# A change to a kernel

A Trainium2 kernel in raw Bass. Each change is traced through the code before it is run; then its result is given, and at the end why.

## The inputs

From the reference program:

~~~python
D_MODEL = 1024
BATCH = 1
SEQ = 256
DEPTH = 2
HEAD_DIM = 64
N_MIXERS = 2
DSW_GROUPS = ((128, 1), (512, 4), (2048, 16))
DSW_N_GROUPS = len(DSW_GROUPS)
DSW_HEADS_PER_GROUP = D_MODEL // (2 * HEAD_DIM)
DSW_HEADS = DSW_N_GROUPS * DSW_HEADS_PER_GROUP
DSW_OUT_WIDTH = DSW_HEADS_PER_GROUP * HEAD_DIM
MOBA_HEADS = D_MODEL // HEAD_DIM
MOBA_BLOCK = 256
MOBA_TOPK = 3
MOBA_Q_CHUNK = 32
D_FF = 4 * D_MODEL
REL_BUCKETS = 32
REL_MAX_DISTANCE = 2048
BIAS_HEADS = max(DSW_HEADS, MOBA_HEADS)
N_A_LAYERS = (DEPTH + 1) // 2
N_B_LAYERS = DEPTH // 2
EPS = 1e-6
NEG = -1e30
SCALE = HEAD_DIM ** -0.5
CTX_LEN = 256
GRID_W = 64
ROPE_THETA = 10000.0
QBLK = 128
A_HEADS = (D_MODEL // 2) // HEAD_DIM
A_KV_HEADS = A_HEADS // 4
A_WIDTH = A_HEADS * HEAD_DIM
B_WIDTH = D_MODEL - A_WIDTH
CONV_WIDTH = 31
AB_IN = A_WIDTH + 2 * A_KV_HEADS * HEAD_DIM + 2 * B_WIDTH
C_HEADS = (D_MODEL // 2) // HEAD_DIM
C_KV_HEADS = C_HEADS // 4
C_WIDTH = C_HEADS * HEAD_DIM
WINDOW = 128
def setup_inputs(seed=0):
    out = dict(first_inputs(seed))
    for name, value in second_inputs(seed + 1).items():
        if name != "x":
            out[name + "_2"] = value
    return out
def setup_inputs(seed=0):
    import zlib
    import numpy as np
    out = dict(_drawn_inputs(seed))
    spreads = {}
    factors = {'norm_mix': 4.647,
     'norm_ffn': 3.232,
     'a_q_gain': 8.0,
     'a_k_gain': 8.0,
     'b_q_gain': 8.0,
     'b_k_gain': 8.0,
     'ctx_2': 3.723,
     'mod_b_2': 2.802,
     'ln1_g_2': 8.0,
     'ln2_g_2': 5.759,
     'q_norm_a_2': 8.0,
     'k_norm_a_2': 8.0,
     'conv_b_2': 8.0,
     'conv_ln_g_2': 8.0,
     'conv_ln_b_2': 8.0,
     'q_norm_c_2': 8.0,
     'k_norm_c_2': 22.826,
     'sink_c_2': 8.0,
     'pool_scale_2': 8.0,
     'rt_grp_b_2': 8.0,
     'rt_exp_b_2': 8.0}
    for name, (base, spread) in spreads.items():
        noise = np.random.default_rng([zlib.crc32(name.encode()), seed]).standard_normal(out[name].shape)
        drawn = base * np.exp(spread * noise) if base else spread * noise
        out[name] = jnp.asarray(drawn.astype(out[name].dtype))
    for name, factor in factors.items():
        out[name] = (out[name] * factor).astype(out[name].dtype)
    return out
~~~

## The kernel

This version passes the check below. Parts that the changes do not touch are left out, as marked.

~~~python
from contextlib import ExitStack
import numpy as np
import concourse.bass as bass
from concourse import mybir
def Record(**fields):
    return type("Record", (), fields)
F32, I32, U32 = mybir.dt.float32, mybir.dt.int32, mybir.dt.uint32
ALU, ACT, AX = mybir.AluOpType, mybir.ActivationFunctionType, mybir.AxisListType.X
P = 128
D = 1024
KD = D // P
SEQ = CTX = 256
HD = 64
# ... lines 14 to 16 left out
BANK = 512
# ... lines 18 to 20 left out
A_HEADS, B_HEADS = NG * GH, 16
BUCKETS, MAX_DIST = 32, 2048
TOEP = 384
# ... lines 24 to 29 left out
EG, EPG = 4, 8
NE = EG * EPG
CAP = 64
# ... lines 33 to 52 left out
def shape_constants():
# ... lines 54 to 57 left out
    parts["slot"] = np.tile(np.arange(CAP), (P, 1))
# ... lines 59 to 61 left out
    parts["first"] = np.tile(EG - np.arange(EG), (P, 1))
# ... lines 63 to 121 left out
    def tiles(self, n, trips=1):
# ... lines 123 to 140 left out
def build(nc, ins, out):
    ctx = ExitStack()
    with ctx:
# ... lines 144 to 148 left out
        def sems(stage, names):
            return Record(**{n: sem(f"{stage}_{n}") for n in names.split()})
# ... lines 151 to 163 left out
        xn = sb("xn", [P, 2, D])
# ... lines 165 to 177 left out
        PS = ctx.enter_context(nc.psum_tensor("PS", [P, 8, BANK], F32))
# ... lines 179 to 181 left out
        ident = C("ident")
        def area(off, *shape):
            n = int(np.prod(shape))
            assert off + n <= ARENA, (off, n)
            a = arena[:, off:off + n]
            if len(shape) == 2:
                return a.rearrange("p (a b) -> p a b", a=shape[0])
            if len(shape) == 3:
                return a.rearrange("p (a b c) -> p a b c", a=shape[0], b=shape[1])
            return a
        XT = area(0, KD, SEQ + CTX)
# ... lines 193 to 199 left out
        bias_a = dram("bias_a", (A_HEADS, P, SEQ))
        bias_b = dram("bias_b", (B_HEADS, P, SEQ))
# ... lines 202 to 231 left out
        def use(tile, i=0):
            return i * tile.per + tile.first
        def tile_full(eng, tile, i=0):
            eng.wait_ge(full[tile.slot], (use(tile, i) + 1) * 16)
        def tile_used(eng, tile, i=0):
            eng.wait_ge(used[tile.slot], use(tile, i) + 1)
# ... lines 238 to 241 left out
        s_diag, s_brow, s_bsb, s_bd = sem("diag_loaded"), sem("bias_rows"), sem("bias_rows_ready"), sem("bias_stored")
        def norm_stage(src, dst, gain, shift, ready, bank=0, col=0, spare=None):
# ... lines 244 to 252 left out
        def at(eng, *events):
            for s, v in events:
                eng.wait_ge(s, v)
# ... lines 256 to 270 left out
        def act_norm_sums(act, n, tiles=(0, 1)):
# ... lines 272 to 293 left out
        def dve_norm(dve, n, between=None):
# ... lines 295 to 298 left out
        def norm_out(eng, n, half):
            for k in range(4 * half, 4 * half + 4):
                if k % 2 == 0:
                    eng.wait_ge(n.s.turned, n.b.turned + k // 2 + 1)
                src, dst = PS[:, n.bank + k // 2, (k % 2) * SEQ:(k % 2 + 1) * SEQ], n.dst[:, k, :]
                g, b = n.gain[:, k:k + 1], None if n.shift is None else n.shift[:, k:k + 1]
                if half == 0:
                    if b is None:
                        eng.activation(dst, src, ACT.Copy, scale=g).then_inc(n.s.out, 1)
                    else:
                        eng.activation(dst, src, ACT.Identity, scale=g, bias=b).then_inc(n.s.out, 1)
                elif b is None:
                    eng.tensor_scalar(dst, src, g, None, ALU.mult).then_inc(n.s.out, 1)
                else:
                    eng.tensor_scalar(dst, src, g, b, ALU.mult, ALU.add).then_inc(n.s.out, 1)
        def qkv_stage(src, units, normed, squares, rotated=None, hold=False):
# ... lines 315 to 341 left out
        def heads(n, dst, gain=None, rope=None, dup=1):
            return Record(n=n, dst=dst, gain=gain, rope=rope, dup=dup, pairs=n * dup // 2)
        def pe_qkv(pe, q, between=None):
# ... lines 345 to 369 left out
        def act_qkv(act, q):
            waiting = []
            for u, w in enumerate(q.units):
                at(act, w.done)
                if w.v is not None:
                    n = w.width - w.v_src
                    act.copy(w.v, PS[:, u % 4, w.v_src:w.v_src + n]).then_inc(q.s.value, 1)
# ... lines 377 to 390 left out
        def act_heads_out(act, q, w):
            act.wait_ge(q.s.turned, q.b.turned + w.n + 1)
            src = PS[:, 4 + w.n % 4, 0:w.qk.pairs * P].rearrange("p (a b) -> p a b", a=w.qk.pairs)
            if w.qk.gain is None:
                act.copy(w.qk.dst, src).then_inc(q.s.out, 1)
            else:
                act.activation(w.qk.dst, src, ACT.Copy, scale=w.qk.gain).then_inc(q.s.out, 1)
        def stat(i, n):
            return small[:, 16 + (i * 2 + n % 2) * 8:24 + (i * 2 + n % 2) * 8]
        def dve_qkv(dve, q, between=None):
            own = own_steps(dve)
            for u, w in enumerate(q.units):
# ... lines 403 to 417 left out
                dst = q.normed[:, w.n % 3, 0:h * w.qk.dup * HD].rearrange("p (h c d) -> p h c d", c=w.qk.dup, d=HD)
# ... lines 419 to 441 left out
        def paired_attention(steps, ready, probs, turned, turned_bank, score_bank, score_bufs, out_bank, biased=True,
                             sinks=None):
# ... lines 444 to 459 left out
        def pe_pairs(pe, a, between=None):
            s, b0, n = a.s, a.b, len(a.steps)
            at(pe, *a.ready)
            for i in range(n + 2):
                if i < n:
                    if i >= a.score_bufs:
                        at(pe, a.read[i - a.score_bufs])
                    for u, col, lhs, rhs in a.steps[i].scores:
                        w = rhs.shape[-1]
                        bank = a.score_bank(i, u) + col // BANK
                        mm = pe.matmul(PS[:, bank, col % BANK:col % BANK + w], lhs, rhs, start=True, stop=True)
                    mm.then_inc(s.scores, 1)
                if between:
                    between(2 * i)
                j = i - 2
                if j >= 0:
                    pe.wait_ge(s.copied, b0.copied + a.copies_to[j + 1])
                    if j:
                        pe.wait_ge(s.out, b0.out + j)
                    blocks = a.steps[j].width // P
                    for m in range(blocks):
                        for u in range(2):
                            col = (u * blocks + m) * P
                            mm = pe.matmul(PS[u * HD:(u + 1) * HD, a.out_bank, 0:P], a.steps[j].values[u][m],
                                           a.probsT[j % len(a.probsT)][:, col:col + P],
                                           start=(m == 0), stop=(m == blocks - 1))
                    mm.then_inc(s.values, 1)
                j = i - 1
                if 0 <= j < n:
                    blocks = a.steps[j].width // P
                    for m in range(2 * blocks):
                        u = m // blocks
                        if m % blocks == 0:
                            pe.wait_ge(s.normed, b0.normed + 2 * j + u + 1)
                        bank = m // 4
                        if m % 4 == 0:
                            last = a.turned_free(j, bank)
                            if last:
                                pe.wait_ge(s.copied, b0.copied + last)
                        mm = pe.transpose(PS[:, a.turned_bank(j) + bank, (m % 4) * P:(m % 4 + 1) * P],
                                          a.probs(j, u)[:, (m % blocks) * P:(m % blocks + 1) * P], ident)
                        if m % 4 == 3 or m == 2 * blocks - 1:
                            mm.then_inc(s.turned, 1)
                if between:
                    between(2 * i + 1)
        def pair_scores(a, i, u):
            bank = a.score_bank(i, u)
            return PS[:, bank:bank + 2, :].rearrange("p a b -> p (a b)")[:, 0:a.steps[i].width]
        def act_pairs(act, a, between=None):
            s, b0, n = a.s, a.b, len(a.steps)
            for i in range(n + 1):
                if i < n:
                    for u in range(2):
# ... lines 513 to 516 left out
                        else:
                            act.wait_ge(s.top, b0.top + i + 1)
                            if i >= 2:
                                act.wait_ge(s.turned, b0.turned + a.copies_to[i - 1])
# ... lines 521 to 529 left out
                if j >= 0:
                    if j >= len(a.probsT):
                        act.wait_ge(s.values, b0.values + j - len(a.probsT) + 1)
                    for c in range(a.copies[j]):
                        act.wait_ge(s.turned, b0.turned + a.copies_to[j] + c + 1)
                        cols = slice(c * BANK, min((c + 1) * BANK, 2 * a.steps[j].width))
                        act.copy(a.probsT[j % len(a.probsT)][:, cols],
                                 PS[:, a.turned_bank(j) + c, 0:cols.stop - cols.start]).then_inc(s.copied, 1)
        def dve_pairs(dve, a, between=None):
            s, b0, n, own = a.s, a.b, len(a.steps), own_steps(dve)
            def biased_tops(i):
                st = a.steps[i]
                at(dve, *st.bias_ready)
                if i >= 2:
                    dve.wait_ge(s.turned, b0.turned + a.copies_to[i - 1])
# ... lines 545 to 555 left out
            def plain_tops(i):
                bank = a.score_bank(i, 0)
                own(dve.tensor_reduce(pair_col(0, i), PS[:, bank:bank + 2, 0:a.steps[i].width], AX, ALU.max))
                own.wait()
                dve.tensor_scalar(pair_col(3, i), pair_col(0, i), -SCALE, None, ALU.mult).then_inc(s.top, 1)
            for i in range(n + 2):
# ... lines 562 to 564 left out
                if between:
                    between(i)
# ... lines 567 to 570 left out
                if i < n:
# ... lines 572 to 574 left out
                        own(dve.tensor_tensor(pair_col(1, i), pair_col(1, i), pair_col(3, i), ALU.add))
                        own.wait()
                    own(dve.reciprocal(pair_col(2, i), pair_col(1, i)))
                    own.wait()
# ... lines 579 to 585 stand in the diff
            products = 0
            for u, w in enumerate(units):
                if all(later.tile is not w.tile for later in units[u + 1:]):
                    w.done = (used[w.tile.slot], w.tile.first + 1)
# ... lines 590 to 607 stand in the diff
            w = x.units[u]
# ... lines 609 to 615 stand in the diff
        def dve_proj(dve, x, units=None):
            for u, w in enumerate(x.units):
                if units is not None and u not in units:
# ... lines 619 to 625 stand in the diff
                    src = gated
                dve.tensor_tensor(w.res, w.res, src, ALU.add).then_inc(x.s.added, 1)
        def ffn_stage(l, tiles, ready):
            two, pairs = 2 * FF_TILES, MOD_N // 2
            s, b = shared("mlp", w1=FF_TILES, relu=two, hidden=two, added=4, mod_step=2 * pairs * MOD_STEPS,
                          mod_sum=pairs, mod_row=pairs, mod_bias=32 * pairs, mod_out=32 * pairs)
            return Record(l=l, t=tiles, ready=ready, s=s, b=b, done=[(s.added, b.added + 4)],
# ... lines 633 to 635 left out
        macc = (modacc[:, :, :], xn[:, :, :].rearrange("p a (b c) -> p (a b) c", c=BANK))
        def pe_ffn(pe, f, tail=None):
            s, b0 = f.s, f.b
            def w1(tile, j, i=0):
                tile_full(pe, tile, i)
                for b in range(2):
                    if not isinstance(j, int) or j:
                        pe.wait_ge(s.relu, b0.relu + 2 * j - 1 + b)
                    for c in (2 * b, 2 * b + 1):
                        for k in range(KD):
                            mm = pe.matmul(PS[:, b, (c % 2) * 2 * P:(c % 2 + 1) * 2 * P],
                                           w8(tile)[:, k, c * P:(c + 1) * P], XL[:, k, :],
                                           start=(k == 0), stop=(k == KD - 1))
                    mm.then_inc(used[tile.slot] if b else s.w1, 1)
            def w2(tile, j, half, i=0, first=False, last=False):
# ... lines 651 to 658 left out
                mm.then_inc(used[tile.slot], 1)
# ... lines 660 to 668 left out
            at(pe, *f.ready)
# ... lines 670 to 711 left out
        def dve_ffn(dve, f, rows=None, tail=None):
# ... lines 713 to 718 left out
            def mod_part(r, b, tile, i, ks):
                base = b0.mod_step + (2 * r + b) * MOD_STEPS
                for k in ks:
                    for v in range(2):
# ... lines 723 to 728 left out
                        ins.then_inc(used[tile.slot] if n == MOD_STEPS else s.mod_step, 1)
# ... lines 730 to 755 left out
            for t in range(2):
                for h in range(2):
                    r = hx[:, t, h * BANK:(h + 1) * BANK]
                    dve.tensor_tensor(r, r, PS[:, 4 + 2 * t + h, :], ALU.add).then_inc(s.added, 1)
# ... lines 760 to 772 left out
        QK0, W0 = 2048, 12288
# ... lines 774 to 777 left out
        units = []
        for n in range(9):
            for t in range(2):
                dst = qkT[:, 4 * n:4 * n + 4, t * P:(t + 1) * P] if n < 6 else None
                units.append(unit(T_aqkv[n], t, qk=heads(8, dst, vcol("a_q_gain" if n < 3 else "a_k_gain")) if n < 6
                                  else None, v=v_a[:, t, (n - 6) * BANK:(n - 5) * BANK] if n >= 6 else None))
        q_a = qkv_stage(XL, units, **qkv_bufs)
        def paired_steps(pairs, groups, k_pair0, v, bias_of, ready_of, out):
            steps = []
            for p in range(pairs):
                for t in range(2):
# ... lines 789 to 795 left out
                    steps.append(Record(scores=scores, values=values, width=groups * keys,
# ... lines 797 to 800 left out
        xn_flat = xn[:, :, :].rearrange("p a b -> p (a b)")
        wide = 2 * NG * SEQ
        bias_bufs_a = [x.rearrange("p (u g k) -> p u g k", u=2, g=NG)
                       for x in (xn_flat[:, 0:wide], area(W0 + 4608, wide), area(0, wide))]
        bias_bufs_b = [x.rearrange("p (h k) -> p h k", h=8) for x in (xn_flat, area(0, 8 * SEQ))]
        ot_a = area(11264, 4, SEQ)
        at_a = paired_attention(
            paired_steps(GH // 2, NG, 12, v_a, lambda p, u: bias_bufs_a[p % 3][:, u],
                         lambda p: [(s_bias[p % 3], 32 * (p // 3 + 1))], ot_a),
            q_a.done, lambda i, u: area(W0 + 1536 * (i % 2) + 768 * u, 768)[:, 0:NG * P * (i % 2 + 1)],
            [area(W0 + 3072, wide)], lambda j: 4, lambda i, u: 2 * u, 1, 7)
        at_a.turned_free = lambda j, bank: at_a.copies_to[j - 1] + min(bank + 1, at_a.copies[j - 1]) if j else 0
        pr_a = proj_stage(lambda k: ot_a[:, k, :], [
            Record(tile=T_awo[0], t=t, terms=[(k, w4(T_awo[0])[:, k, h * BANK:(h + 1) * BANK]) for k in range(4)],
# ... lines 815 to 820 left out
        units = []
        for n in range(6):
            for t in range(2):
                dst = qkT[:, 4 * n:4 * n + 4, t * P:(t + 1) * P] if n < 4 else None
                units.append(unit(T_bqkv[n], t, qk=heads(8, dst, vcol("b_q_gain" if n < 2 else "b_k_gain")) if n < 4
                                  else None, v=v_b[:, t, (n - 4) * BANK:(n - 3) * BANK] if n >= 4 else None))
        q_b = qkv_stage(XL, units, **qkv_bufs)
        ot_b = area(8192, 8, SEQ)
        at_b = paired_attention(
            paired_steps(B_HEADS // 2, 1, 8, v_b,
# ... lines 831 to 842 stand in the diff
            pe.wait_ge(m.s.weights, m.b.weights + 64)
            for t in tiles:
                for k in range(KD):
# ... lines 846 to 851 stand in the diff
            return tile.rows if tile.slot is None else w4(tile)
        def mid_ready(eng, tile):
            if tile.slot is None:
# ... lines 855 to 857 left out
        def mid_done(tile):
            return tile.done if tile.slot is None else used[tile.slot]
        def mid_used(eng, tile):
            if tile.slot is None:
                eng.wait_ge(tile.done, tile.done_at)
            else:
# ... lines 864 to 876 stand in the diff
            for t in range(T):
                mm = pe.matmul(PS[:, 5, (t + 1) * NE:(T + 1) * NE].rearrange("p (t e) -> p t e", e=NE), ones,
                               m.picked[:, t:t + 1, :].to_broadcast([P, T - t, NE]), start=False, stop=(t == T - 1))
# ... lines 880 to 888 left out
            at(pe, (s.token_copied, T))
            def turn_x(u, done):
                for k in range(KD):
                    mm = pe.matmul(PS[:, 4 + u, k * CAP:(k + 1) * CAP],
                                   Xg[0:CAP, u, :].rearrange("p (m k) -> p k m", k=KD)[:, k, :],
                                   ident[0:CAP, 0:CAP], start=True, stop=True, is_transpose=k > 0)
                mm.then_inc(done, 1)
            def gate_up(u, gate, up, gate_done, up_done):
                xT = XgT[:, u, :].rearrange("p (k c) -> p k c", k=KD)
                gate, up = columns_of(gate), columns_of(up)
                for k in range(KD):
                    g = pe.matmul(PS[0:CAP, u, :], xT[:, k, :], gate[k], start=(k == 0), stop=(k == KD - 1))
                    if k == KD - 1:
                        g.then_inc(gate_done, 1) if gate_done is not None else None
                    h = pe.matmul(PS[CAP:P, u, :], xT[:, k, :], up[k], start=(k == 0), stop=(k == KD - 1))
                h.then_inc(up_done, 1)
            def turn_h(done):
                for k in range(4):
                    mm = pe.matmul(PS[:, 6, k * CAP:(k + 1) * CAP],
                                   hid[CAP:P, :].rearrange("p (m k) -> p k m", k=4)[:, k, :], ident[CAP:P, CAP:P],
# ... lines 909 to 988 left out
                    down(0, dn, o.down)
                    pe.wait_ge(o.step, i * STEPS + Y_COPIED)
        def combine_order(T):
# ... lines 992 to 1003 stand in the diff
                act.activation(m.gexp[:, t, :], m.logits[:, t, 0:EG], ACT.Exp, bias=m.ngtop[:, t:t + 1],
                               accum_out=m.gsum[:, t:t + 1]).then_inc(s.group_exp, 1)
            act.wait_ge(s.expert_gap, b0.expert_gap + 1)
            act.activation(m.ratio, m.gap, ACT.Exp).then_inc(s.expert_exp, 1)
# ... lines 1008 to 1012 left out
            def x_out(u, done):
                act.copy(XgT[:, u, :], PS[:, 4 + u, :]).then_inc(done, 1)
            def swish_gate(u, done):
                act.activation(swish[CAP:P, :], PS[0:CAP, u, :], ACT.Silu).then_inc(done, 1)
            def y_out(u, done):
                act.copy(Yo[:, u, :], PS[:, 2 + u, :]).then_inc(done, 1)
# ... lines 1019 to 1074 left out
        def dve_moe(dve, m, first=None, after=None):
# ... lines 1076 to 1088 left out
            dve.wait_ge(s.logits, b0.logits + T // 2)
            dve.wait_ge(s.weights, b0.weights + 64)
# ... lines 1091 to 1095 left out
            do(dve.tensor_tensor(m.gmark, m.gmark, over(C("first"), shape, 1), ALU.mult))
# ... lines 1097 to 1108 left out
            dve.tensor_scalar(m.ngtop, m.gtop, -1.0, None, ALU.mult).then_inc(s.group_top, 1)
            dve.tensor_tensor(m.gap, m.etop[:, :, 1], m.etop[:, :, 0], ALU.subtract).then_inc(s.expert_gap, 1)
# ... lines 1111 to 1119 left out
            dve.tensor_tensor(m.slot_hot, over(C("slot"), [P, n, CAP], 1), over(pos, [P, n, CAP], 2),
                              ALU.is_equal).then_inc(s.placed, 1)
# ... lines 1122 to 1134 left out
            def place_overflow():
# ... lines 1136 to 1143 left out
                start, blk, slot = flat(m.start), flat(m.blk), flat(m.slot)
# ... lines 1145 to 1159 left out
                dve.tensor_tensor(m.slot_hot, over(C("slot"), [P, n, CAP], 1), over(slot, [P, n, CAP], 2),
                                  ALU.is_equal).then_inc(s.placed, 1)
# ... lines 1162 to 1168 left out
            def weights():
                dve.wait_ge(s.expert_exp, b0.expert_exp + 1)
                dve.wait_ge(s.group_exp, b0.group_exp + T)
# ... lines 1172 to 1227 left out
            for n, t in enumerate(combine_order(T)):
                res, rows = (hx, cx)[t // 2][:, t % 2, :], fetched[:, n]
# ... lines 1230 to 1233 left out
                dve.tensor_tensor(res, res, rows[:, 1, :], ALU.add).then_inc(s.combined, 1)
                if after:
                    after(n)
        def router_loads(pool, m):
            pool.dma_start(m.rw[:, :, 0:EG], ins["rt_grp_w_2"][m.l].rearrange("(k p) e -> p k e", p=P))\
                .then_inc(m.s.weights, 16)
            pool.dma_start(m.rw[:, :, EG:], ins["rt_exp_w_2"][m.l].rearrange("(k p) e -> p k e", p=P))\
                .then_inc(m.s.weights, 16)
            pool.dma_start(m.rb[:, 0:EG], ins["rt_grp_b_2"][m.l:m.l + 1, :].to_broadcast([P, EG]))\
                .then_inc(m.s.weights, 16)
            pool.dma_start(m.rb[:, EG:], ins["rt_exp_b_2"][m.l:m.l + 1, :].to_broadcast([P, NE]))\
                .then_inc(m.s.weights, 16)
# ... lines 1246 to 1326 left out
        s_mod = sems("mod", "rows turned copied gain")
# ... lines 1328 to 1347 left out
        def grouped_steps(tiles, out, keys_of, bias_of=None):
# ... lines 1349 to 1382 left out
        L.at = second_attention(grouped_steps(4, ot_ab, lambda t: (0, 512) if t < 2 else (SEQ, SEQ + CTX)),
                                L.qc.done + L.q.done + glu_done, 6, biased=False)
# ... lines 1385 to 1389 left out
        L.pr = proj_stage(lambda k: ot_ab[:, k, :] if k < 4 else MT[:, k, :], out_units(T_abo, (2, 3), (0, 1)),
                          L.at.done, temp=area(12288, 2, BANK))
        L.nc2 = norm_stage(cx, XT[:, :, SEQ:SEQ + CTX], gain_of(0, 1, 1), shift_of(0, 1, 1),
                           [(L.pr.s.added, L.pr.b.added + 4)])
        L.nx2 = norm_stage(hx, XT[:, :, 0:SEQ], gain_of(0, 0, 1), shift_of(0, 0, 1), L.pr.done)
        L = second[1]
        L.nc = norm_stage(cx, XT[:, :, SEQ:SEQ + CTX], gain_of(1, 1, 0), shift_of(1, 1, 0), [])
        L.nx = norm_stage(hx, XT[:, :, 0:SEQ], gain_of(1, 0, 0), shift_of(1, 0, 0), [], bank=4, col=8,
                          spare=area(12544, D))
        pooled_in = area(7168, 2, BANK)
        units = attention_units(T_cd[0], T_cd[1], (0, 1), (0, 1, 2, 3), "q_norm_c_2", "k_norm_c_2")
        units += [unit(T_cd[2], t, v=pooled_in[:, t, :]) for t in range(2)]
        L.q = qkv_stage(XT, units, **rope_bufs)
# ... lines 1403 to 1405 left out
        pooled = xn[:, :, :].rearrange("p a b -> p (a b)")[:, 0:4 * SEQ].rearrange("p (a b) -> p a b", a=4)
        MT1 = area(4096, 8, SEQ)
        s_band = sems("band", "loaded table weights sinks")
# ... lines 1409 to 1411 left out
        L.at = second_attention(
            grouped_steps(2, MT1, lambda t: (0, 512), lambda t: band[:, t:t + 1, :]),
            L.q.done + [(s_band.loaded, 16), (s_nsinks, 1)], 7,
            sinks=lambda p, u, sign: sinks[:, (1 - sign) // 2, 2 * p:2 * p + 2][:, u if isinstance(u, slice) else slice(u, u + 1)])
        L.pr = proj_stage(lambda k: MT1[:, k, :], out_units(T_cdo, (0, 1)), L.at.done + [(s_pool.out, 4)])
        L.nx2 = norm_stage(hx, XT[:, :, 0:SEQ], gain_of(1, 0, 1), shift_of(1, 0, 1), L.pr.done)
# ... lines 1418 to 1423 left out
        token_rows = area(6144, 2, D)
# ... lines 1425 to 1427 left out
        spare_pieces = (
            dict(down_a=[(area(0, 4, D), 0)],
                 gate_b=[(modacc[:, :, :], 0), (xn[:, :, :].rearrange("p a (b c) -> p (a b) c", c=BANK), 4)],
                 up_b=[(eighths(16576, 4), 0), (eighths(10240, 4), 4)]),
            dict(gate_a=[(eighths(8192, 4), 0), (eighths(15616, 4), 4)],
                 down_a=[(area(0, 4, D), 0)],
                 gate_b=[(modacc[:, :, :], 0), (xn[:, :, :].rearrange("p a (b c) -> p (a b) c", c=BANK), 4)],
                 up_b=[(eighths(17664, 3), 0), (modbias[:, :].rearrange("p (a b) -> p a b", a=1), 3),
                       (eighths(10240, 4), 4)]))
        def moe_stage(l, tiles, T):
            m = Record(l=l, tiles=tiles, T=T, over=blocks_most(tiles * P) - NE)
# ... lines 1439 to 1445 stand in the diff
                              fetched0=16, fetched1=16, fetched2=8 * (tiles - 2), fetched3=8 * (tiles - 2),
                              weighted=tiles, weights_ready=1, spare_used=3 + l,
                              spare_loaded=16 * sum(len(pieces) for pieces in spare_pieces[l].values()))
# ... lines 1449 to 1452 left out
            for n, part in enumerate([p for p in ("gate_a", "down_a", "gate_b", "up_b") if p in spare_pieces[l]]):
                pieces = spare_pieces[l][part]
                columns = [piece[:, k, :] for piece, _ in pieces for k in range(piece.shape[1])]
                m.spare[part] = Record(slot=None, pieces=pieces, columns=columns, rows=pieces[0][0],
                                       loaded=m.s.spare_loaded, loaded_at=all_loaded,
                                       done=m.s.spare_used, done_at=m.b.spare_used + n + 1)
            m.mid = Record(**{**T.mid, **m.spare})
# ... lines 1460 to 1465 left out
                a = area(col[0], *shape)
                col[0] += size
                return a if dt is None else a.bitcast(dt)
# ... lines 1469 to 1474 stand in the diff
            m.esel, m.gap, m.ratio, m.den, m.wts = take(2, tiles), take(tiles), take(tiles), take(tiles), take(2, tiles)
            m.hot, m.picked, m.hot_token = take(2, tiles, NE), take(tiles + 1, NE), take(2, tiles, NE)
            m.count, m.more = take(NE), take(NE, FULL)
# ... lines 1478 to 1481 left out
            m.blk, m.slot = take(2, tiles), take(2, tiles)
            m.slot_hot, m.over_hot = take(n, CAP), take(n, OVER)
            m.idx, m.row = take(NB, dt=U32), take(NB, dt=U32)
# ... lines 1485 to 1488 left out
        moes = [moe_stage(0, 4, T_moe[0]),
                moe_stage(1, 2, T_moe[1])]
        second[1].nc.ready = [(moes[0].s.combined, moes[0].b.combined + 2), (s_mod.copied, 2), (s_mod.gain, 8)]
        second[1].nx.ready = moes[0].done
# ... lines 1493 to 1499 left out
        browA = arena[0:A_HEADS, 18432:18432 + TOEP]
        browB = arena[0:B_HEADS, 18432 + TOEP:18432 + 2 * TOEP]
        vector_rows = []
        for name, row in VEC.items():
            a = ins[name]
            flat = a.rearrange("a b -> (a b)") if len(a.shape) == 2 else a
            if flat.shape[0] == HD:
                for half in range(2):
                    vector_rows.append((vrows[row:row + 1, half * HD:(half + 1) * HD],
                                        flat.rearrange("(r c) -> r c", r=1)))
            else:
                n = flat.shape[0] // P
                vector_rows.append((vrows[row:row + n, :], flat.rearrange("(r c) -> r c", c=P)))
# ... lines 1513 to 1515 left out
        def vector_loads(eng, loaded, which):
            for dst, src in vector_rows[which]:
                eng.dma_start(dst, src).then_inc(loaded, 16)
# ... lines 1519 to 1534 left out
        def _(sp):
            def load(tile, src, i=0):
                assert tile.first or isinstance(i, int)
                if tile.first:
                    sp.wait_ge(used[tile.slot], use(tile, i))
                kk, n = src.shape[1], src.shape[2]
                sp.dma_start(ring[:, tile.slot, 0:kk * n].rearrange("p (k n) -> p k n", k=kk), src)\
                    .then_inc(full[tile.slot], 16)
# ... lines 1543 to 1545 left out
            def ffn_loads(l, T):
                w1, w2, mw = ins["ffn_w1"][l], ins["ffn_w2"][l], ins["mod_w_2"][l]
                def rows(j):
# ... lines 1549 to 1583 left out
            def moe_loads(m):
# ... lines 1585 to 1608 left out
                def overflow_loads(i):
                    with sp.If(extra > i):
                        e = sp.value_load(m.regs[0:1, i:i + 1], min_val=0, max_val=NE - 1)
                        for n, (t, (name, k)) in enumerate(zip(m.T.over, names)):
                            sp.wait_ge(used[t.slot], t.times)
# ... lines 1614 to 1622 left out
            moe_loads(moes[0])
            fetch_rows(sp, moes[0])
# ... lines 1625 to 1629 left out
            moe_loads(moes[1])
            fetch_rows(sp, moes[1])
            for n, t in enumerate(combine_order(2)):
                sp.wait_ge(moes[1].s.combined, moes[1].b.combined + n + 1)
# ... lines 1634 to 1636 left out
        def _(pe):
# ... lines 1638 to 1640 left out
            pe.transpose(PS[:, 5, 0:FIRST], vrows[0:FIRST], ident[0:FIRST, 0:FIRST]).then_inc(s_vT, 1)
            pe.wait_ge(s_vrows, 16 * (N_VACT - 1))
            pe.wait_ge(s_vrows_pool, 16 * (N_VLOADS - N_VACT))
            pe.transpose(PS[:, 4, 0:VROWS], vrows, ident[0:VROWS, 0:VROWS]).then_inc(s_vT, 1)
# ... lines 1645 to 1648 left out
            pe_pairs(pe, at_a)
            pe_proj(pe, pr_a)
# ... lines 1651 to 1654 left out
            def turn_mod(l, bank):
                pe.wait_ge(s_mod.rows, 16 * (l + 1))
                pe.transpose(PS[:, bank, 0:96], modrows[0:96, l, :], ident[0:96, 0:96]).then_inc(s_mod.turned, 1)
# ... lines 1658 to 1660 left out
            pe.wait_ge(s_conv.w_rows, 16)
            for c in range(4):
                mm = pe.transpose(PS[:, 7, c * TAPS:(c + 1) * TAPS], convrows[:, c * P:(c + 1) * P],
                                  ident[0:TAPS, 0:TAPS])
# ... lines 1665 to 1677 stand in the diff
            def ctx_norm():
                pe_norm(pe, L0.nc)
            at(pe, *mod_ready, (s_conv.w_ready, 1))
            pe_ffn(pe, f_b, tail=ctx_norm)
            def gated_products(stream, c):
# ... lines 1683 to 1685 left out
                for n, tile in enumerate(T_ab[2:4]):
                    if c == 0:
                        tile_full(pe, tile)
                    for k in range(KD):
                        mm = pe.matmul(PS[:, 4 + 2 * (c % 2) + n, 0:SEQ], w8(tile)[:, k, c * P:(c + 1) * P],
                                       XT[:, k, stream * SEQ:(stream + 1) * SEQ], start=(k == 0), stop=(k == KD - 1))
                    mm.then_inc(used[tile.slot] if stream == 0 and c == 3 else s_glu.product, 1)
# ... lines 1693 to 1696 left out
            pe_qkv(pe, L0.qc, between=ctx_gated_first)
            at(pe, *[(s, v) for w in L0.qc.units for s, v in w.free])
# ... lines 1699 to 1706 left out
            pe_qkv(pe, L0.q, between=x_gated_first)
# ... lines 1708 to 1719 left out
            pe_pairs(pe, L0.at, between=conv_products)
# ... lines 1721 to 1726 left out
            for u in range(2):
                pe_proj_part(pe, L0.pr, u, 0, 4)
# ... lines 1729 to 1732 left out
            for u in range(2, 6):
                pe_proj_part(pe, L0.pr, u, 0, 4)
            pe.wait_ge(s_conv.out, 4)
            for u in range(6):
                pe_proj_part(pe, L0.pr, u, 4, 8)
            at(pe, *L0.nc2.ready)
            pe_norm(pe, L0.nc2)
            for u in range(6, 8):
                pe_proj_part(pe, L0.pr, u, 0, 8)
            at(pe, *L0.nc2.done)
# ... lines 1743 to 1750 stand in the diff
            at(pe, *L1.nx.done)
            pe_qkv(pe, L1.q)
            at(pe, *L1.q.done)
            pe_pairs(pe, L1.at)
            at(pe, *L1.at.done)
            at(pe, (s_band.table, 16), (s_band.weights, 16))
# ... lines 1757 to 1766 left out
            mm.then_inc(s_pool.mixed, 1)
            pe_proj(pe, L1.pr)
            at(pe, *L1.pr.done)
# ... lines 1770 to 1776 stand in the diff
            vector_loads(act, s_vfirst, slice(0, 1))
            vector_loads(act, s_vrows, slice(1, N_VACT))
            act.dma_start(diag, ins["shape_diag"]).then_inc(s_diag, 16)
# ... lines 1780 to 1785 left out
            for j, name in enumerate(("c_2", "c_ctx_2")):
                act.activation(silu_c[:, :, j], vcol(name, 0, KD), ACT.Silu).then_inc(s_silu, 1)
# ... lines 1788 to 1794 left out
            act_pairs(act, at_b)
# ... lines 1796 to 1818 left out
            def diagonals(first, last):
                for k in range(first, min(last, TAPS)):
                    if k >= DIAGS:
                        act.wait_ge(s_conv.product, k - DIAGS + 1)
                    act.activation(diags[:, k % DIAGS, :], ident, ACT.Copy, scale=convw[:, CONV_PE, k:k + 1])\
# ... lines 1824 to 1862 left out
            act.wait_ge(moes[0].s.combined, moes[0].b.combined + 3)
# ... lines 1864 to 1885 left out
        def _(dve):
# ... lines 1887 to 1905 left out
            def modulation(l, bank):
                dve.wait_ge(s_mod.turned, l + 1)
                dve.tensor_copy(modT[:, l * 96:(l + 1) * 96], PS[:, bank, 0:96]).then_inc(s_mod.copied, 1)
# ... lines 1909 to 1953 left out
            def tap(n):
                stream, k, c = 1 - n // (CONV_DVE * TAPS), n // CONV_DVE % TAPS, n % CONV_DVE
                src, dst = glu[:, c, stream, k:k + SEQ], conv[:, c, stream, :]
# ... lines 1957 to 1984 left out
            dve_pairs(dve, L0.at, between=taps_beside)
# ... lines 1986 to 1997 left out
            dve_proj(dve, L0.pr, range(4))
            dve_norm_rows(dve, L0.nc2)
            dve_proj(dve, L0.pr, range(4, 6))
            norm_out(dve, L0.nc2, 1)
            dve_proj(dve, L0.pr, range(6, 8))
# ... lines 2003 to 2007 left out
            dve_moe(dve, moes[0], first=lambda: rope_tables(L1), after=norms_beside)
# ... lines 2009 to 2020 left out
            dve_proj(dve, L1.pr)
            at(dve, *L1.pr.done)
            dve_norm(dve, L1.nx2)
            dve_moe(dve, moes[1])
        @block.gpsimd
# ... lines 2026 to 2036 stand in the diff
                    pool.dma_start(bias_bufs_a[p % 3][:, u], src).then_inc(s_bias[p % 3], 16)
# ... lines 2038 to 2044 stand in the diff
            at(pool, *q_a.done)
# ... lines 2046 to 2052 stand in the diff
                    .then_inc(s_mod.rows, 16)
# ... lines 2054 to 2060 stand in the diff
            bias_load_b(1)
            L0, L1 = second
            def rope_loads(L, q_name, k_name):
                pool.dma_start(rope_src.rearrange("p a b -> p (a b)"), ins["shape_rope"]).then_inc(L.s.rope_loaded, 16)
                for v, name in enumerate((q_name, k_name)):
# ... lines 2066 to 2071 left out
            at(pool, *pr_b.done)
# ... lines 2073 to 2077 left out
            router_loads(pool, moes[0])
# ... lines 2079 to 2086 left out
            def next_layer():
                router_loads(pool, moes[1])
                rope_loads(L1, "q_norm_c_2", "k_norm_c_2")
            pool_moe(pool, moes[0], beside=next_layer, gates_in=lambda: gate_loads(L0, 1, 2, L0.s.gate2))
            at(pool, *moes[0].done)
            pool.dma_start(band.rearrange("p a b -> p (a b)"), ins["shape_window"].rearrange("p a b -> p (a b)"))\
                .then_inc(s_band.loaded, 16)
            pool.dma_start(pool_w, ins["pool_w_2"][0].rearrange("g c d -> c g d")).then_inc(s_band.weights, 16)
# ... lines 2095 to 2099 left out
            pool_moe(pool, moes[1], gates_in=lambda: gate_loads(L1, 1, 1, L1.s.gate2))
# ... lines 2101 to 2106 left out
    arrays.update(shape_table=table, shape_diag=diag, shape_rope=rope, shape_window=window, shape_pool=band)
# ... lines 2108 to 2112 left out
~~~

## The check

Each version is built for the chip and then run in the instruction-level simulator with its race detector on. The run must end, and the outputs must be finite and agree with the reference within bounds. A version can fail by a data race, a semaphore race, a deadlock, NaN or inf, wrong values, a read of memory that it has not written, or a refusal by the build. The simulator fills memory that was never written with NaN and refuses most reads of bytes that still belong to an earlier tile.

## Change 1, to the kernel above

~~~diff
--- before.py
+++ after.py
@@ -579,7 +579,7 @@
                     for u in range(2):
                         p = a.probs(i, u)
                         dve.tensor_scalar(p, p, pair_col(2, i)[:, u:u + 1], None, ALU.mult).then_inc(s.normed, 1)
-        def proj_stage(src, units, ready, temp=None, bank=lambda u: u % 8):
+        def proj_stage(src, units, ready, temp=None):
             n = len(units)
             s, b = shared("project", product=n - len({id(w.tile) for w in units}),
                           gated=n * (units[0].gate is not None), added=n)
@@ -590,18 +590,16 @@
                 else:
                     products += 1
                     w.done = (s.product, b.product + products)
-            return Record(src=src, units=units, s=s, b=b, ready=ready, done=[(s.added, b.added + n)], bank=bank,
+            return Record(src=src, units=units, s=s, b=b, ready=ready, done=[(s.added, b.added + n)],
                            temp=temp if temp is not None else xn[:, :, 0:BANK])
-        def pe_proj(pe, x, first=0):
+        def pe_proj(pe, x):
             at(pe, *x.ready)
             for u, w in enumerate(x.units):
-                if u < first:
-                    continue
                 tile_full(pe, w.tile)
                 if u >= 8:
                     pe.wait_ge(x.s.added, x.b.added + u - 7)
                 for i, (k, rhs) in enumerate(w.terms):
-                    mm = pe.matmul(PS[:, x.bank(u), :], x.src(k)[:, w.t * P:(w.t + 1) * P], rhs,
+                    mm = pe.matmul(PS[:, u % 8, :], x.src(k)[:, w.t * P:(w.t + 1) * P], rhs,
                                    start=(i == 0), stop=(i == len(w.terms) - 1))
                 mm.then_inc(w.done[0], 1)
         def pe_proj_part(pe, x, u, first, last):
@@ -609,7 +607,7 @@
             tile_full(pe, w.tile)
             for i in range(first, last):
                 k, rhs = w.terms[i]
-                mm = pe.matmul(PS[:, x.bank(u), :], x.src(k)[:, w.t * P:(w.t + 1) * P], rhs,
+                mm = pe.matmul(PS[:, u % 8, :], x.src(k)[:, w.t * P:(w.t + 1) * P], rhs,
                                start=(i == 0), stop=(i == len(w.terms) - 1))
             if last == len(w.terms):
                 mm.then_inc(w.done[0], 1)
@@ -619,7 +617,7 @@
                     continue
                 gated = x.temp[:, u % 2, :]
                 at(dve, w.done)
-                src = PS[:, x.bank(u), :]
+                src = PS[:, u % 8, :]
                 if w.gate is not None:
                     dve.tensor_tensor(gated, src, w.gate, ALU.mult).then_inc(x.s.gated, 1)
                     dve.wait_ge(x.s.gated, x.b.gated + u + 1)
@@ -831,12 +829,12 @@
                          lambda p, u: bias_bufs_b[p // 4][:, 2 * (p % 4) + u:2 * (p % 4) + u + 1],
                          lambda p: [(s_bias[p // 4], (64, 32)[p // 4] + 16)], ot_b),
             q_b.done, lambda i, u: area(W0 + 512 * (i % 2) + 256 * u, 256)[:, 0:P * (i % 2 + 1)],
-            [area(W0 + 1024, BANK), area(W0 + 1536, BANK)], lambda j: 4 + j % 2, lambda i, u: 2 * (i % 2) + u, 2, 7)
-        at_b.turned_free = lambda j, bank: at_b.copies_to[j - 1] if j >= 2 else 0
+            [area(W0 + 1024, BANK), area(W0 + 1536, BANK)], lambda j: 4 + j % 3, lambda i, u: 2 * (i % 2) + u, 2, 7)
+        at_b.turned_free = lambda j, bank: at_b.copies_to[j - 2] if j >= 3 else 0
         pr_b = proj_stage(lambda k: ot_b[:, k, :], [
             Record(tile=T_bwo[h], t=t, terms=[(k, w8(T_bwo[h])[:, k, :]) for k in range(8)],
                     res=hx[:, t, h * BANK:(h + 1) * BANK], gate=None) for h in range(2) for t in range(2)],
-            at_b.done, bank=lambda u: u if u else 6)
+            at_b.done)
         n_b2 = norm_stage(hx, XL, vcol("norm_ffn", 8, 8), None, pr_b.done)
         f_b = ffn_stage(1, T_ffn[1], n_b2.done)
         def pe_logits(pe, m, tiles):
@@ -846,6 +844,28 @@
                     mm = pe.matmul(PS[:, 4, t * (EG + NE):(t + 1) * (EG + NE)], XT[:, k, t * P:(t + 1) * P],
                                    m.rw[:, k, :], start=(k == 0), stop=(k == KD - 1))
             mm.then_inc(m.s.logits, 1)
+        TOKEN_BANK = {2: 5, 3: 2, 0: 0, 1: 2}
+        def token_order(T):
+            return (2, 3, 0, 1) if T == 4 else (0, 1)
+        def token_bank(T, t):
+            return TOKEN_BANK[t] if T == 4 else 2 * t
+        def pe_logits_x(pe, m):
+            pe.wait_ge(m.s.weights, m.b.weights + 64)
+            for k in range(KD):
+                mm = pe.matmul(PS[0:EG + NE, 7, 0:SEQ], m.rw[:, k, :], XT[:, k, 0:SEQ],
+                               start=(k == 0), stop=(k == KD - 1))
+            mm.then_inc(m.s.logits_turned, 1)
+        def pe_logits_turned(pe, m):
+            pe.wait_ge(m.s.logits_kept, m.b.logits_kept + 1)
+            for t in range(2):
+                mm = pe.transpose(PS[:, 4, t * (EG + NE):(t + 1) * (EG + NE)], m.logitsT[:, t * P:(t + 1) * P],
+                                  ident[0:EG + NE, 0:EG + NE])
+            mm.then_inc(m.s.logits, 1)
+        def pe_token(pe, m, t):
+            bank = token_bank(m.tiles, t)
+            for k in range(KD):
+                mm = pe.transpose(PS[:, bank + k // 4, (k % 4) * P:(k % 4 + 1) * P], XT[:, k, t * P:(t + 1) * P], ident)
+            mm.then_inc(m.s.token_turned, 1)
         def columns_of(tile):
             return tile.columns if tile.slot is None else [w8(tile)[:, k, :] for k in range(KD)]
         def rows_of_tile(tile):
@@ -864,13 +884,15 @@
                 tile_used(eng, tile)
         def pe_moe(pe, m):
             s, b0, T = m.s, m.b, m.tiles
-            for t in range(T):
-                if t >= 2:
-                    pe.wait_ge(s.token_copied, b0.token_copied + t - 1)
-                for k in range(KD):
-                    mm = pe.transpose(PS[:, 2 * (t % 2) + k // 4, (k % 4) * P:(k % 4 + 1) * P],
-                                      XT[:, k, t * P:(t + 1) * P], ident)
-                mm.then_inc(s.token_turned, 1)
+            if T == 4:
+                pe_token(pe, m, 3)
+            else:
+                pe_token(pe, m, 0)
+            pe_logits_turned(pe, m)
+            if T == 4:
+                pe_token(pe, m, 0)
+                pe.wait_ge(s.token_copied, b0.token_copied + 2)
+            pe_token(pe, m, 1)
             pe.wait_ge(s.picked, b0.picked + 1)
             pe.matmul(PS[:, 5, 0:(T + 1) * NE], C("before"), m.picked.rearrange("p t e -> p (t e)"),
                       start=True, stop=False)
@@ -992,12 +1014,19 @@
             return (2, 3, 0, 1)[4 - T:] if T == 4 else (0, 1)
         def act_moe(act, m):
             s, b0, T = m.s, m.b, m.tiles
-            for t in range(T):
-                act.wait_ge(s.token_turned, b0.token_turned + t + 1)
-                row = (xn, token_rows)[t // 2][:, t % 2, :]
-                act.copy(row, PS[:, 2 * (t % 2):2 * (t % 2) + 2, :].rearrange("p a b -> p (a b)"))\
+            def logits_out():
+                act.wait_ge(s.logits_turned, b0.logits_turned + 1)
+                act.copy(m.logitsT, PS[0:EG + NE, 7, 0:SEQ]).then_inc(s.logits_kept, 1)
+            if T == 2:
+                logits_out()
+            for n, t in enumerate(token_order(T)):
+                act.wait_ge(s.token_turned, b0.token_turned + n + 1)
+                row, bank = (xn, token_rows)[t // 2][:, t % 2, :], token_bank(T, t)
+                act.copy(row, PS[:, bank:bank + 2, :].rearrange("p a b -> p (a b)"))\
                    .then_inc(s.token_copied, 1)
-                act.wait_ge(s.token_copied, b0.token_copied + t + 1)
+                if T == 4 and n == 0:
+                    logits_out()
+                act.wait_ge(s.token_copied, b0.token_copied + n + 1)
                 act.dma_start(tokens_d[t * P:(t + 1) * P, :], row).then_inc(s.token_stored[t % 2], 16)
             act.wait_ge(s.group_top, b0.group_top + 1)
             for t in range(T):
@@ -1439,7 +1468,7 @@
             m.blocks = NE + m.over
             T2, E = tiles // 2 * 16, NE // 2 * 16
             m.s, m.b = shared("moe", token_turned=tiles, token_copied=tiles, token_stored0=T2, token_stored1=T2,
-                              weights=64, logits=tiles // 2, group_top=1, group_exp=tiles, expert_gap=1, expert_exp=1,
+                              weights=64, logits=tiles // 2, logits_turned=1, logits_kept=1, group_top=1, group_exp=tiles, expert_gap=1, expert_exp=1,
                               picked=1, rank=1, placed=2, ids=4, routed=3, row_known=2, cleared=1, gathered0=E, gathered1=E,
                               x_turned=NE, xT=NE, swish=NE, hidden=NE, h_turned=NE, hT=NE, y_copied=NE + 2,
                               y_stored0=E, y_stored1=E, stored=1, combined=tiles,
@@ -1469,6 +1498,7 @@
             m.rw = modrow[:, 0:KD * (EG + NE)].rearrange("p (k e) -> p k e", k=KD)
             m.rb = modrow[:, KD * (EG + NE):(KD + 1) * (EG + NE)]
             m.logits = take(tiles, EG + NE)
+            m.logitsT = area(12288, SEQ)[0:EG + NE]
             m.gtop, m.gsel, m.ngtop, m.gsum = take(tiles), take(tiles), take(tiles), take(tiles)
             m.gmark, m.gexp = take(tiles, EG), take(tiles, EG)
             m.masked, m.etop, m.eidx = take(tiles, NE), take(tiles, 8), take(tiles, 8, dt=U32)
@@ -1665,13 +1695,8 @@
             mm.then_inc(s_conv.w_turned, 1)
             at(pe, *n_b1.done)
             pe_qkv(pe, q_b)
-            def first_unit(slot):
-                p = (slot - 6) // 4
-                if slot >= 6 and slot % 4 == 2 and p < KD:
-                    pe.wait_ge(at_b.s.out, at_b.b.out + 2 * p + 1)
-                    pe_proj_part(pe, pr_b, 0, p, p + 1)
-            pe_pairs(pe, at_b, between=first_unit)
-            pe_proj(pe, pr_b, first=1)
+            pe_pairs(pe, at_b)
+            pe_proj(pe, pr_b)
             pe_awake(pe, 5, 3)
             pe_norm(pe, n_b2)
             L0, L1 = second
@@ -1743,8 +1768,10 @@
             pe.wait_ge(L0.pr.s.added, L0.pr.b.added + 5)
             pe_logits(pe, moes[0], (2, 3))
             pe_norm(pe, L0.nx2)
+            at(pe, *L0.pr.done)
+            pe_token(pe, moes[0], 2)
             at(pe, *L0.nx2.done)
-            pe_logits(pe, moes[0], (0, 1))
+            pe_logits_x(pe, moes[0])
             pe_moe(pe, moes[0])
             pe_norm(pe, L1.nc)
             pe_norm(pe, L1.nx)
@@ -1770,7 +1797,7 @@
             pe_awake(pe, 7, 3)
             pe_norm(pe, L1.nx2)
             at(pe, *L1.nx2.done)
-            pe_logits(pe, moes[1], (0, 1))
+            pe_logits_x(pe, moes[1])
             pe_moe(pe, moes[1])
         @block.scalar
         def _(act):
@@ -2026,11 +2053,10 @@
         def _(pool):
             vector_loads(pool, s_vrows_pool, slice(N_VACT, N_VLOADS))
             pool.wait_ge(s_bsb, 2)
-            def bias_store(rows, dst):
+            for rows, dst in ((browA, bias_a), (browB, bias_b)):
                 src = bass.AP(tensor=rows.tensor, offset=rows.offset + P - 1,
                               ap=[[ARENA, dst.shape[0]], [-1, P], [1, SEQ]])
                 pool.dma_start(dst, src).then_inc(s_bd, 16)
-            bias_store(browA, bias_a)
             def bias_load_a(p):
                 for u in range(2):
                     src = bias_a[2 * p + u:A_HEADS:GH].rearrange("g p k -> p g k")
@@ -2038,7 +2064,7 @@
             def bias_load_b(half):
                 pool.dma_start(bias_bufs_b[half], bias_b[8 * half:8 * half + 8].rearrange("h p k -> p h k"))\
                     .then_inc(s_bias[half], 16)
-            pool.wait_ge(s_bd, 16)
+            pool.wait_ge(s_bd, 32)
             at(pool, *n_a1.done)
             bias_load_a(0)
             bias_load_a(1)
@@ -2046,7 +2072,6 @@
             bias_load_a(2)
             pool.wait_ge(at_a.s.top, at_a.b.top + 4)
             bias_load_a(3)
-            bias_store(browB, bias_b)
             pool_ffn(pool, f_a)
             def mod_rows(l):
                 pool.dma_start(modrows[0:96, l, :], mod_d[l].rearrange("j (r c) -> (j r) c", c=P))\
@@ -2054,7 +2079,6 @@
             at(pool, *f_a.mod_stored, *f_a.done)
             mod_rows(0)
             pool.dma_start(convrows, ins["conv_w_2"][0]).then_inc(s_conv.w_rows, 16)
-            pool.wait_ge(s_bd, 32)
             at(pool, *n_b1.done)
             bias_load_b(0)
             at(pool, *q_b.done)
~~~

### Trace

1. Hunks in order.
   - `proj_stage`, `pe_proj`, `pe_proj_part`, `dve_proj`: `bank` and `first` go; the bank is `u % 8`.
   - `at_b`: turned bank `4 + j % 3` with a new `turned_free`. `pr_b` unit 0 moves from bank 6 to 0.
   - New helpers: `token_bank`, `pe_logits_x` (bank 7), `pe_logits_turned` (bank 4), `pe_token`.
   - `pe_moe` and `act_moe`: new token order and `logits_out`.
   - `shared("moe")`: adds `logits_turned`, `logits_kept`. New `m.logitsT` at arena 12288..12543.
   - PE stream: `first_unit` removed, `pe_token(pe, moes[0], 2)` added early, `pe_logits_x` in both layers.
   - Pool: both bias stores come first, with one wait of 32 on `s_bd`.

2. Does three-way rotation free a turned bank in time? `at_b` has 16 steps with keys 128 or 256, so `2 * width` is at most 512 and each step makes one copy. `copies_to[j + 1]` counts the copies through step j, as the values wait shows. Steps 0, 1, 2 take banks 4, 5, 6 with no wait. Step 3 returns to bank 4 and waits `copies_to[1]`, the copy of step 0. Step 15 uses bank 4 and waits `copies_to[13]`, the copy of step 12, its previous owner. ACT reads through the same `a.turned_bank(j)`. Exact match.

3. Is bank 6 free when step 2 writes it? Scores use `2 * (i % 2) + u`, banks 0..3; the output is bank 7. `q_b` also used banks 4..7 for turned heads, and `at_b` is ready on `q_b.done`. The old unit 0 left bank 6 with this same diff. No second tenant remains.

4. SBUF `probsT` has two buffers. ACT still waits `values` for `j - 2`, and `biased_tops` still waits `copies_to[i - 1]` before `probs` reuse. The larger PSUM rotation changes neither wait.

5. `pr_b` unit 0 now writes bank 0, last used by step 14's scores. `pe_proj` starts with `at(pe, *x.ready)`, which is `at_b.done`, so the exps and the output copies are over. Units 0..3 take banks 0..3, and `dve_proj` reads `u % 8`, the same. The counts are unchanged: one increment per unit, on its `w.done`. The norm `n_b2` transposes into banks 0..3 depend on rows normalised after `pr_b.done`.

6. Bias stores: `pool.wait_ge(s_bsb, 2)` covers both row sets before either store. Two DMAs give 32 in total, and the wait is for exactly 32, so neither can fill for the other. `bias_load_b` comes later on Pool, beyond that wait. The removed second wait is subsumed.

7. Layer 0, early token: `pe_token(pe, moes[0], 2)` reads `XT` columns 256..383, the `nc2` output, and PE has passed `at(pe, *L0.nc2.done)`. It writes banks 5 and 6. These held `L0.pr` units 5 and 6, and the new `at(pe, *L0.pr.done)` covers their DVE reads. `nx2` occupies banks 0..3, the logits of tiles 2 and 3 occupy bank 4. Closed.

8. `pe_logits_x`: output `PS[0:36, 7, 0:256]`, stationary `[128, 36]`, moving `[128, 256]`; 36 output partitions and 1 KiB, inside a bank. It waits 64 on the weights and `L0.nx2.done` for `XT[:, :, 0:SEQ]`. Bank 7's unit 7 is covered by `L0.pr.done`. In layer 1, `L1.at.done` and `L1.pr.done` precede it; `pe_awake(pe, 7, 3)` is on PE, where matmuls complete in program order per the Trainium skill's TensorE page.

9. Cycle check for T=4. PE issues token 2, logits_x, token 3, then waits `logits_kept` 1. ACT waits `token_turned` 1, copies banks 5 and 6, waits `logits_turned` 1, copies to `logitsT`, increments `logits_kept`. Neither side needs a later step of the other. PE then does the transposes, token 0, and waits `token_copied` 2. ACT provides 2 after tile 3's copy, which needs `token_turned` 2, already issued. For T=2 ACT calls `logits_out` first and PE's logits_x precedes everything. No cycle.

10. Token bank reuse for T=4: the order is 2, 3, 0, 1 in banks 5-6, 2-3, 0-1, 2-3. Token 1 reuses banks 2-3 after `token_copied` 2, covering tiles 2 and 3. Banks 0..3 came free with `L0.nx2.done`. The rank matmul into bank 5 follows that same `token_copied` wait on PE, so tile 2's read is over. For T=2 banks 0-1 and 2-3 do not repeat.

11. `logits` counts: T=4 gets one from `pe_logits` for tiles 2 and 3 and one from `pe_logits_turned`, making 2 = `T // 2`; T=2 gets 1. Bank 4 columns 0..71 and 72..143 are disjoint. The Trainium skill's PSUM page says a start clears bits, not data, and the first groups are finished, so columns 72..143 survive. The transposes take `[36, 128]` with `ident[0:36, 0:36]` into `[128, 36]`: legal shapes, SBUF operands, fp32 out.

12. `token_stored[t % 2]`: the order changes to 2, 0 on semaphore 0 and 3, 1 on semaphore 1; totals are 32 each. Could a reader depend on the first 16 meaning tile 0? Its wait lines are left out. The two DMAs on one semaphore were not chained before either, so a partial wait could already be met by mixed increments; the full total is insensitive to order. `row` for t=2 is `token_rows[:, 0]`, for t=0 `xn[:, 0]`, as before. `xn` is written only after the `nx2` transposes, since `token_turned` follows them on PE.

13. `XT` overlay by `area(0, 4, D)`: the last `XT` read is still the last token transpose, so a wait on the full `token_turned` still covers the logits. That load's wait is left out.

14. `m.logitsT` at 12288..12543: `L0.pr` `temp` covers it, and its last DVE read is ordered by `L0.pr.done` on PE, then `logits_turned` to ACT. The printed spare pieces miss it: `eighths(10240, 4)` ends at 12288, the next ones start at 15616 or above, and `spare=area(12544, D)` starts just past it. The base of `take` is left out. Only partitions 0..35 are written, and those alone are read, after `logits_kept`. If `m.logits` sat there, its DVE write would follow the `logits` increment on the last transpose.

15. The two new names in `shared` get bases by the same keyword form as the others; its body is left out. Each is incremented once per layer and waited at `b0 + 1`.

16. Weighing: no printed line yields a fault. The riskiest new access is token 1 into banks 2-3 after tile 3, together with tile 2 in bank 5, and `pe.wait_ge(s.token_copied, b0.token_copied + 2)` closes both. The remaining doubt is the hidden base of `take` against 12288 and the hidden store waits. A pass is forecast.

Verdict before the run: it passes the check (chance of passing: 80 in 100).

### Result

The version passed the check. It also gave the right result on a Trainium2 chip.

## Why change 1 passed

A near version failed with a data race:

~~~text
PsumBankConflict: PSUM bank conflict (core 0): PE WRITE(PS) and the earlier Activation READ(PS) both use PSUM bank 5, partitions 0-31, and nothing orders them: the earlier instruction is Activation instruction #441 and engine PE is only synchronized with Activation instructions through #435.
Prior Instruction I-6316 : ACT TensorCopy wait:S[moe_token_turned]>=4 out=[dt.float32@xn_set+1024:[[2048, 128], [1, 1024]]] in=[dt.float32@PS_set+2560:[[4096, 128], [1, 1024]]]  update:S[moe_token_copied]++1
[cut]
~~~

From that version to this one:

~~~diff
--- before.py
+++ after.py
@@ -845,5 +845,5 @@
                                    m.rw[:, k, :], start=(k == 0), stop=(k == KD - 1))
             mm.then_inc(m.s.logits, 1)
-        TOKEN_BANK = {2: 5, 3: 2, 0: 0, 1: 5}
+        TOKEN_BANK = {2: 5, 3: 2, 0: 0, 1: 2}
         def token_order(T):
             return (2, 3, 0, 1) if T == 4 else (0, 1)
@@ -892,5 +892,5 @@
             if T == 4:
                 pe_token(pe, m, 0)
-                pe.wait_ge(s.token_copied, b0.token_copied + 1)
+                pe.wait_ge(s.token_copied, b0.token_copied + 2)
             pe_token(pe, m, 1)
             pe.wait_ge(s.picked, b0.picked + 1)
~~~

The tightest place is the layer 0 token turns. With `TOKEN_BANK = {2: 5, 3: 2, 0: 0, 1: 2}` tiles 2, 3, 0, 1 fill banks 5-6, 2-3, 0-1, 2-3. Two things must be over on ScalarE. Tile 3's copy must end before tile 1 enters banks 2-3. Tile 2's copy must end before the rank matmul writes `PS[:, 5, 0:(T + 1) * NE]`. `pe.wait_ge(s.token_copied, b0.token_copied + 2)` orders both, and no later token sits in bank 5.

The near version put tile 1 in banks 5-6 and waited for one copy. Its message names an ACT copy with `moe_token_turned>=4`, output `xn_set+1024` and input `PS_set+2560`. Since 2560 is 5 × 512, this is tile 1's copy out of bank 5. The PE write is not identified by the message; it is likely the rank matmul, which waits for `picked` and for no fourth `token_copied`. Here the fourth copy reads banks 2-3. The printed `at(pe, (s.token_copied, T))` makes PE wait for it in layer 0 before `turn_x`.

The deciding rule, from the Trainium skill's PSUM page and the message, is that two engines on one bank and quadrant must be ordered.

The trace in hindsight. The forecast was right. Step 10 decided it: it listed the banks by tile and tied both the reuse of banks 2-3 and the rank matmul in bank 5 to `token_copied` 2. It did not follow tile 1's own copy to the next writer of banks 2-3; the printed `at(pe, (s.token_copied, T))` stands there before `turn_x`, which in layer 0 asks for all four copies. Steps 12, 13, 14 and 15 rested partly on left-out lines: the readers of `token_stored`, the load over `XT`, the base of `take`, the body of `shared`. The pass settles these for the simulator on these inputs, and the chip run gave the right result.

To carry over. When a token tile moves to another PSUM bank, check both the tile that held the bank before and the next matmul into it: each copy out must be ordered before that write, and where a `token_copied` wait on PE does this, its count must include that very copy in the new order.
